# A change to a kernel

A Trainium2 kernel in Tile. Each change is traced through the code before it is run; then its result is given, and at the end why.

## The inputs

From the reference program:

~~~python
D_MODEL = 2048
BATCH = 1
SEQ = 256
DEPTH = 2
N_A_LAYERS = (DEPTH + 1) // 2
N_B_LAYERS = DEPTH - N_A_LAYERS
RET_HEADS = 8
RET_DK = D_MODEL // RET_HEADS
RET_DV = 2 * RET_DK
RET_VDIM = RET_HEADS * RET_DV
RET_CHUNK = 128
ROPE_BASE = 10000.0
GN_EPS = 1e-5
ATT_HEADS = 16
ATT_DH = D_MODEL // ATT_HEADS
MOBA_BLOCK = 256
MOBA_TOPK = 3
MOBA_QCHUNK = 16
REL_BUCKETS = 32
REL_MAX_DIST = 1024
D_FF = 4 * D_MODEL
PLE_DIM = 256
RMS_EPS = 1e-6
NEG_INF = -1e30
kernel_name = "yoco_retention_moba_hybrid"
_drawn_inputs = setup_inputs
def setup_inputs(seed: int = 0) -> dict:
    key = jax.random.key(seed)
    ks = jax.random.split(key, 20)
    f32 = jnp.float32
    def normal(k, shape, fan_in):
        return jax.random.normal(k, shape, f32) * (fan_in ** -0.5)
    def gain(k, shape):
        return 1.0 + 0.02 * jax.random.normal(k, shape, f32)
    ret_cols = 2 * D_MODEL + 2 * RET_VDIM
    return {
        "x": jax.random.normal(ks[0], (BATCH, SEQ, D_MODEL), f32),
        "p": jax.random.normal(ks[1], (DEPTH, BATCH, SEQ, PLE_DIM), f32),
        "ret_norm_g": gain(ks[2], (N_A_LAYERS, D_MODEL)),
        "ret_w_in": normal(ks[3], (N_A_LAYERS, D_MODEL, ret_cols), D_MODEL),
        "ret_w_out": normal(ks[4], (N_A_LAYERS, RET_VDIM, D_MODEL), RET_VDIM),
        "kv_norm_g": gain(ks[5], (D_MODEL,)),
        "w_kv": normal(ks[6], (D_MODEL, 2 * D_MODEL), D_MODEL),
        "att_norm_g": gain(ks[7], (N_B_LAYERS, D_MODEL)),
        "att_w_q": normal(ks[8], (N_B_LAYERS, D_MODEL, D_MODEL), D_MODEL),
        "att_w_o": normal(ks[9], (N_B_LAYERS, D_MODEL, D_MODEL), D_MODEL),
        "rel_bias": 0.5 * jax.random.normal(ks[10], (REL_BUCKETS, ATT_HEADS), f32),
        "mlp_norm_g": gain(ks[11], (DEPTH, D_MODEL)),
        "mlp_w_up": normal(ks[12], (DEPTH, D_MODEL, D_FF), D_MODEL),
        "mlp_w_down": normal(ks[13], (DEPTH, D_FF, D_MODEL), D_FF),
        "ple_norm_g": gain(ks[14], (DEPTH, D_MODEL)),
        "ple_w_up": normal(ks[15], (DEPTH, PLE_DIM, D_MODEL), PLE_DIM),
        "ple_w_gate": normal(ks[16], (DEPTH, D_MODEL, D_MODEL), D_MODEL),
        "final_norm_g": gain(ks[17], (D_MODEL,)),
    }
def setup_inputs(seed=0):
    import zlib
    import numpy as np
    out = dict(_drawn_inputs(seed))
    spreads = {}
    factors = {'kv_norm_g': 8.0,
     'att_norm_g': 8.0,
     'mlp_norm_g': 2.77,
     'ple_norm_g': 42.32,
     'final_norm_g': 8.08}
    for name, (base, spread) in spreads.items():
        noise = np.random.default_rng([zlib.crc32(name.encode()), seed]).standard_normal(out[name].shape)
        drawn = base * np.exp(spread * noise) if base else spread * noise
        out[name] = __import__('jax').numpy.asarray(drawn.astype(out[name].dtype))
    for name, factor in factors.items():
        out[name] = (out[name] * factor).astype(out[name].dtype)
    return out
~~~

## The kernel

This version passes the check below. Parts that the changes do not touch are left out, as marked.

~~~python
import math
import numpy as np
import concourse.bacc as bacc
import concourse.bass as bass
import concourse.tile as tile
from concourse import mybir
from concourse.bass_utils import run_bass_kernel_spmd
F32 = mybir.dt.float32
F32R = mybir.dt.float32r
I32 = mybir.dt.int32
AF = mybir.ActivationFunctionType
ALU = mybir.AluOpType
AX = mybir.AxisListType
P = 128
S = 256
D = 2048
KD = D // P
DEPTH = 2
RH, RDK, RDV = 8, 256, 512
RV = RH * RDV
AH, DH = 16, 128
GH = 4
FF = 4 * D
FH = FF // 2
PD = 256
RMS_EPS = 1e-6
GN_EPS = 1e-5
NEG = -1e30
UC = 1024
LEAD = 4
LOOK = 4
SOON = 3
HOLD = 4
EVERY = 4
WARM = 9
FILL = 5
BR = 32
G_RET, G_MLP0, G_PLE0, G_KV, G_ATT, G_MLP1, G_PLE1, G_FIN = range(8)
def order_a(tiles, per, lead):
    out = [(n, u) for u in range(per) for n in range(lead)]
    return out + [(n, u) for n in range(lead, tiles) for u in range(per)]
def pack(units):
    u = units.reshape(-1, 2, P, UC).transpose(0, 2, 1, 3)
    return u
def cut_a(w, lead):
    k, n = w.shape
    per, tiles = k // UC, n // P
    u = w.reshape(per, 8, P, tiles, P).transpose(3, 0, 2, 1, 4)
    u = u.reshape(tiles, per, P, UC)
    return np.stack([u[a, b] for a, b in order_a(tiles, per, lead)])
def cut_b(w):
    k, n = w.shape
    u = w.reshape(k // 256, 2, P, n // 512, 512).transpose(3, 0, 2, 1, 4)
    return u.reshape(-1, P, UC)
def cut_d(w):
    u = w.reshape(4, 4, P, 2, 2, P).transpose(0, 3, 2, 4, 1, 5)
    return u.reshape(-1, P, UC)
class Core:
    def __init__(self, nc, tc, pools, io):
        self.nc, self.tc, self.io = nc, tc, io
        self.cp, self.wp, self.sp, self.pp = pools
        self.units, self.tasks = [], {}
        self.raws, self.ready = {}, {}
    def unit(self, src, j, mm):
        self.units.append((src, j, mm))
        return len(self.units) - 1
    def at(self, i, fn):
        self.tasks.setdefault(i, []).append(fn)
    def load(self, i):
        if i >= len(self.units):
            return
        src, j, _ = self.units[i]
        if j % 2:
            return
        t = self.wp.tile([P, 2, UC], F32, name=f"raw{i}", tag="raw", bufs=3)
        self.nc.sync.dma_start(t, self.io[src][j // 2])
        self.raws[i] = self.raws[i + 1] = t
    def conv(self, i):
        if i >= len(self.units):
            return
        raw = self.raws.pop(i)[:, self.units[i][1] % 2, :]
        wh = self.wp.tile([P, UC], F32R, name=f"wh{i}", tag="wh", bufs=LOOK + 1)
        wl = self.wp.tile([P, UC], F32R, name=f"wl{i}", tag="wl", bufs=LOOK + 1)
        if i >= 12 and i % EVERY == 1:
            src, j, _ = self.units[i]
            self.nc.scalar.copy(wh, raw)
            self.nc.scalar.activation(wl, wh.bitcast(F32), AF.Copy, scale=-1.0)
            self.nc.gpsimd.dma_start(wl, self.io[src][j // 2, :, j % 2], accum_op=ALU.add)
        else:
            self.split(wh, wl, raw)
        self.ready[i] = (wh, wl)
    def run(self):
        for fn in self.tasks.pop(-1, []):
            fn()
        done = 2
        for i in range(len(self.units)):
            self.load(i + 6)
            while done <= i + (SOON if i < 12 else LOOK):
                self.conv(done)
                done += 1
            wh, wl = self.ready.pop(i)
            self.units[i][2](wh, wl)
            for fn in self.tasks.pop(i, []):
                fn()
        while self.tasks:
            for fn in self.tasks.pop(min(self.tasks)):
                fn()
    def steps(self, i, gen, each=1):
        if not next(gen, True):
            self.at(i + 1, lambda: self.more(i + 1, gen, each))
    def more(self, i, gen, each):
        for _ in range(each):
            if next(gen, True):
                return
        self.at(i + 1, lambda: self.more(i + 1, gen, each))
    def bank(self, name, tag="mm", bufs=4):
        return self.pp.tile([P, 512], F32, name=name, tag=tag, bufs=bufs)
    def aux(self, name):
        return self.bank(name, "aux", 2)
    def slot(self, name, shape=(P, 512), dt=F32):
        return self.sp.tile(list(shape), dt, name=name, tag="s")
    def small(self, name):
        return self.wp.tile([P, S], F32, name=name, tag="small", bufs=6)
    def mm_a(self, ps, wh, wl, rhs, first, last, turned=False):
        mm = self.nc.tensor.matmul
        cut = [slice(k * P, (k + 1) * P) for k in range(8)]
        for low in (True, False) if turned else (False, True):
            for k, c in enumerate(cut):
                end = last and k == 7 and low != turned
                if low:
                    mm(ps[:, S:], wl[:, c], rhs[k][:, :S], start=False, stop=end)
                else:
                    mm(ps, wh[:, c], rhs[k], start=first and k == 0, stop=end)
    def phase_a(self, name, src, base, tiles, per, lead, rhs, evac):
        banks = {}
        for j, (n, u) in enumerate(order_a(tiles, per, lead)):
            def mm(wh, wl, n=n, u=u):
                if u == 0:
                    banks[n] = self.bank(f"{name}{n}")
                self.mm_a(banks[n], wh, wl, [rhs(u * 8 + k) for k in range(8)], u == 0, u == per - 1, u % 2 == 1)
            i = self.unit(src, base + j, mm)
            if u == per - 1:
                self.at(i, lambda n=n, i=i: self.steps(i, evac(n, banks.pop(n)), 2 if n == tiles - 1 else 1))
    def phase_d(self, name, src, rhs, evac):
        banks = {}
        for u in range(4):
            for v in range(2):
                def mm(wh, wl, u=u, v=v):
                    m = self.nc.tensor.matmul
                    for n in (2 * v, 2 * v + 1):
                        if u == 0:
                            banks[n] = self.bank(f"{name}{n}")
                        ps = banks[n]
                        for j in range(4):
                            c, x = slice((4 * (n % 2) + j) * P, (4 * (n % 2) + j + 1) * P), rhs(4 * u + j)
                            m(ps, wh[:, c], x, start=u + j == 0, stop=False)
                            m(ps[:, S:], wl[:, c], x[:, :S], start=False, stop=u == 3 and j == 3)
                            if u + v + n == 0 and j == 1:
                                self.idle(FILL)
                i = self.unit(src, 2 * u + v, mm)
                if u == 3:
                    for n in (2 * v, 2 * v + 1):
                        self.at(i, lambda n=n, i=i: self.steps(i, evac(n, banks.pop(n))))
    def mm_b(self, ps, wh, wl, x, t, j, first, last):
        mm = self.nc.tensor.matmul
        c, a, b = slice(j * 512, (j + 1) * 512), slice(t * P, (t + 1) * P), slice(S + t * P, S + (t + 1) * P)
        mm(ps, x[:, a], wh[:, c], start=first, stop=False)
        mm(ps, x[:, a], wl[:, c], start=False, stop=False)
        mm(ps, x[:, b], wh[:, c], start=False, stop=last)
    def phase_b(self, name, src, base, per, rhs, evac):
        banks = []
        for u in range(per):
            def mm(wh, wl, u=u):
                if u == 0:
                    banks.extend(self.bank(f"{name}{t}_") for t in range(2))
                for j in range(2):
                    for t in range(2):
                        self.mm_b(banks[t], wh, wl, rhs(2 * u + j), t, j, u + j == 0, u == per - 1 and j == 1)
            i = self.unit(src, base + u, mm)
        self.at(i, lambda: evac(banks))
        return i
    def project(self, name, src, base, per, rhs, evac):
        for c in range(KD // 4):
            b = len(self.units)
            self.phase_b(f"{name}{c}_", src, base + c * per, per, rhs, lambda banks, c=c, i=b + per - 1: evac(c, banks, i))
    def split(self, dst_h, dst_l, src):
        self.nc.scalar.copy(dst_h, src)
        self.nc.vector.tensor_sub(dst_l, src, dst_h.bitcast(F32))
    def fold(self, dst, ps):
        self.nc.scalar.copy(dst, ps[:, :S])
        self.nc.vector.tensor_add(dst, dst, ps[:, S:])
    def scaled(self, n, g, src):
        t = self.slot(f"x{g}_{n}", dt=F32R)
        gs = self.g[:, g, n:n + 1]
        self.nc.scalar.activation(t[:, :S], src, AF.Copy, scale=gs)
        self.nc.vector.scalar_tensor_tensor(t[:, S:], src, gs, t[:, :S].bitcast(F32), op0=ALU.mult, op1=ALU.subtract)
        return t
    def square(self, c):
        if c == 0:
            self.ssq = self.cp.tile([P, 2, KD // 4], F32, name="ssq", tag="ssq", bufs=2)
        for t in range(2):
            self.nc.scalar.activation(self.slot("sq"), self.h[c][:, t], AF.Square, accum_out=self.ssq[:, t, c:c + 1])
    def finish(self, c, i, gains):
        self.square(c)
        st = {}
        def turn():
            for a in range(2):
                ps = st[a] = self.aux("xt")
                for b in range(2):
                    for t in range(2):
                        o, f = 2 * b + t, 2 * a + b
                        self.nc.tensor.transpose(ps[:, o * P:(o + 1) * P], self.h[c][:, t, f * P:(f + 1) * P], self.ident)
        def split(f, g, xs):
            n, b = 4 * c + f, f % 2
            xs[n] = self.scaled(n, g, st[f // 2][:, b * S:(b + 1) * S])
        self.at(i + 1, turn)
        for f in range(4):
            self.at(i + 1 + f // 2, lambda f=f: split(f, gains[0], self.xx))
            if len(gains) > 1:
                self.at(i + 3 + f, lambda f=f: split(f, gains[1], self.x2))
    def rsqrt(self, dst, src, eps, n, scale=1.0):
        v = self.nc.vector
        a = self.cp.tile([P, n], F32, name="rs_a", tag="rs_a", bufs=2)
        y = self.cp.tile([P, n], F32, name="rs_y", tag="rs_y", bufs=2)
        w = self.cp.tile([P, n], F32, name="rs_w", tag="rs_w", bufs=2)
        v.tensor_scalar(a, src, scale, eps, op0=ALU.mult, op1=ALU.add)
        v.tensor_single_scalar(y.bitcast(I32), a.bitcast(I32), 1, ALU.logical_shift_right)
        v.tensor_scalar(y.bitcast(I32), y.bitcast(I32), -1, 0x5F3759DF, op0=ALU.mult, op1=ALU.add)
        for c in (3.0, 12.0, 768.0):
            v.tensor_mul(w, y, y)
            v.tensor_mul(w, w, a)
            v.scalar_tensor_tensor(y, w, c, y, op0=ALU.subtract, op1=ALU.mult)
        if dst is None:
            return y
        v.tensor_scalar_mul(dst, y, -1.0 / 8192.0)
    def stats_a(self):
        m = self.cp.tile([P, 2], F32, name="ms", tag="ms", bufs=2)
        self.nc.vector.reduce_sum(m, self.ssq, axis=AX.X)
        self.nc.vector.tensor_scalar_mul(m, m, 1.0 / D)
        self.rn = self.cp.tile([P, 2], F32, name="rn", tag="rn", bufs=2)
        self.rsqrt(self.rn, m, RMS_EPS, 2)
    def stats_b(self):
        ps = self.aux("rb")
        for t in range(2):
            self.nc.tensor.matmul(ps[:, t * P:(t + 1) * P], self.rn[:, t:t + 1].to_broadcast([P, P]), self.ident, start=True, stop=True)
        self.rb = self.cp.tile([P, S], F32, name="rb", tag="rb", bufs=2)
        self.nc.scalar.copy(self.rb, ps[:, :S])
    def start(self):
        nc, cp, io = self.nc, self.cp, self.io
        self.g = cp.tile([P, 8, KD], F32, name="g")
        nc.scalar.dma_start(self.g, io["gains"])
        warm = cp.tile([P, 2], F32, name="warm")
        nc.vector.memset(warm, 0.0)
        nc.scalar.activation(warm, warm, AF.Silu)
        self.warm(WARM)
        self.h = [cp.tile([P, 2, 512], F32, name=f"h{c}") for c in range(KD // 4)]
        self.xt = [self.slot("xt", (P, 2, S)) for _ in range(KD // 2)]
        self.raws[0] = self.raws[1] = raw = self.wp.tile([P, 2, UC], F32, name="raw0", tag="raw", bufs=3)
        first = io["ret_in"][0]
        dma = nc.sync.dma_start
        def load_x(q):
            dma(self.xt[q], io["xt"][:, 2 * q:2 * q + 2])
        load_x(0)
        dma(raw[:, 0, :256], first[:, 0, :256])
        load_x(1)
        dma(raw[:, 0, 256:], first[:, 0, 256:])
        for c in (slice(0, 512), slice(512, 1024)):
            dma(raw[:, 1, c], first[:, 1, c])
        load_x(2)
        load_x(3)
        self.raws[2] = self.raws[3] = raw2 = self.wp.tile([P, 2, UC], F32, name="raw2", tag="raw", bufs=3)
        for v in range(2):
            dma(raw2[:, v], io["ret_in"][1][:, v])
        load_x(4)
        load_x(5)
        self.load(4)
        load_x(6)
        load_x(7)
        self.ident = cp.tile([P, P], F32, name="ident")
        dma(self.ident, io["ident"])
        self.cs = cp.tile([P, 2, S], F32, name="cs")
        dma(self.cs, io["cs"])
        self.xx = {}
        wh = self.wp.tile([P, UC], F32R, name="wh0", tag="wh", bufs=LOOK + 1)
        wl = self.wp.tile([P, UC], F32R, name="wl0", tag="wl", bufs=LOOK + 1)
        for n in range(2):
            self.start_x(n)
        for c in (slice(0, 256), slice(256, 512)):
            self.split(wh[:, c], wl[:, c], raw[:, 0, c])
            if c.start == 0:
                for n in range(2, 4):
                    self.start_x(n)
        self.split(wh[:, 512:], wl[:, 512:], raw[:, 0, 512:])
        self.ready[0] = (wh, wl)
        wh = self.wp.tile([P, UC], F32R, name="wh1", tag="wh", bufs=LOOK + 1)
        wl = self.wp.tile([P, UC], F32R, name="wl1", tag="wl", bufs=LOOK + 1)
        for c in (slice(0, 512), slice(512, 1024)):
            self.split(wh[:, c], wl[:, c], self.raws.pop(1, raw)[:, 1, c])
        self.ready[1] = (wh, wl)
        for n in range(4, 8):
            self.start_x(n)
    def warm(self, n):
        self.zero = self.slot("zero", dt=F32R)
        self.nc.vector.memset(self.zero.bitcast(F32), 0.0)
        self.idle(n)
    def idle(self, n):
        ps = self.bank("warm", "y", 2)
        for _ in range(n):
            self.nc.tensor.matmul(ps, self.zero[:, :P], self.zero, start=True, stop=True)
    def start_x(self, n):
        self.xx[n] = self.scaled(n, G_RET, self.xt[n // 2][:, n % 2])
    def load_h(self, c):
        self.nc.sync.dma_start(self.h[c], self.io["xn"][:, :, c * 512:(c + 1) * 512])
    def rot_tables(self):
        r = self.rb[:, None, :].to_broadcast([P, 2, S])
        self.nc.vector.tensor_mul(self.cs, self.cs, r)
    def rotate(self, raw, name):
        v = self.nc.vector
        t1, t2 = self.slot(name + "c", (P, 2, S)), self.slot(name + "s", (P, 2, S))
# ... lines 320 to 331 left out
    def retention(self):
        nc = self.nc
        mm = nc.tensor.matmul
        self.ot = {}
        first = len(self.units)
        for i in range(2):
            self.at(first + 2 * i, lambda i=i: [self.start_x(n) for n in range(8 + 4 * i, 12 + 4 * i)])
        for c in range(KD // 4):
            self.at(first + 1 + 2 * c, lambda c=c: self.load_h(c))
            self.at(first + 8 + c, lambda c=c: self.square(c))
        self.at(first + 12, self.stats_a)
        self.at(first + 14, self.stats_b)
        self.at(first + 14, self.rot_tables)
        for hd in range(RH):
            b, st = len(self.units), {}
            def dec(st=st, hd=hd):
                st["dec"] = self.cp.tile([P, 384], F32, name=f"dec{hd}", tag="dec", bufs=2)
                nc.sync.dma_start(st["dec"], self.io["decay"][hd])
            self.at(b, dec)
            def evac_qk(n, ps, st=st, hd=hd):
                nm = "qk"[n // 2]
                if n % 2 == 0:
                    st[nm + "r"] = self.slot(nm + "r", (P, 2, S))
                self.fold(st[nm + "r"][:, n % 2], ps)
                yield
                if n % 2:
                    for _ in range(0 if hd else 8):
                        yield
                    st[nm] = self.rotate(st.pop(nm + "r"), nm)
            if hd:
                self.phase_a(f"qk{hd}_", "ret_in", hd * 24, 4, 2, 1, lambda k: self.xx[k], evac_qk)
            else:
                self.phase_d("qk0_", "ret_in", lambda k: self.xx[k], evac_qk)
            def scores(st=st):
# ... lines 366 to 378 left out
                nc.vector.tensor_mul(s, s, st["dec"])
# ... lines 380 to 383 left out
            def evac_v(banks, st=st):
                st["v"] = self.natural(banks, self.rn)
            self.phase_b(f"v{hd}_", "ret_in", hd * 24 + 8, KD // 2, lambda k: self.xx[k], evac_v)
            def values(st=st):
# ... lines 388 to 397 left out
                mv = self.cp.tile([P, 2, 2], F32, name="mv", tag="mv", bufs=2)
                for t in range(2):
                    bs = self.cp.tile([P, 6], F32, name="bs", tag="bs", bufs=2)
                    nc.vector.bn_stats(bs, ys[t])
                    nc.vector.bn_aggr(mv[:, t], bs)
                r = self.cp.tile([P, 2], F32, name="gr", tag="gr", bufs=2)
# ... lines 404 to 410 left out
            def evac_g(banks, st=st):
                for t in range(2):
                    gs = self.slot("gs")
                    nc.scalar.activation(gs, banks[t], AF.Silu, scale=self.rn[:, t:t + 1])
                    nc.vector.tensor_mul(gs, gs, st["y"][t])
                    st["y"][t] = gs
            self.phase_b(f"g{hd}_", "ret_in", hd * 24 + 16, KD // 2, lambda k: self.xx[k], evac_g)
            def turn(st=st, hd=hd):
                for c in range(4):
                    self.ot[hd * 4 + c] = self.slot(f"ot{hd}_{c}", dt=F32R)
# ... lines 421 to 430 left out
        self.project("ret_out", "ret_out", 0, RV // 256, lambda k: self.ot[k], self.add([G_MLP0]))
    def add(self, gains):
        def evac(c, banks, i):
            for t in range(2):
                self.nc.vector.tensor_add(self.h[c][:, t], self.h[c][:, t], banks[t])
            self.finish(c, i, gains)
        return evac
    def natural(self, banks, r):
        hi, lo = [], []
        for t in range(2):
            a, b = self.slot("vh", dt=F32R), self.slot("vl", dt=F32R)
            sc = r[:, t:t + 1]
            self.nc.scalar.activation(a, banks[t], AF.Copy, scale=sc)
            self.nc.vector.scalar_tensor_tensor(b, banks[t], sc, a.bitcast(F32), op0=ALU.mult, op1=ALU.subtract)
            hi.append(a)
            lo.append(b)
        return hi, lo
    def mlp(self, layer, gains):
        nc = self.nc
        st = {}
        def scales():
            self.stats_a()
            st["r2"] = self.cp.tile([P, 2], F32, name="r2", tag="r2", bufs=2)
            nc.vector.tensor_mul(st["r2"], self.rn, self.rn)
        self.at(len(self.units) + 4, scales)
        act = {}
        for half in range(2):
            def evac_up(n, ps, half=half):
                t = self.small("t")
                self.fold(t, ps)
                s = self.small("s2")
                nc.vector.scalar_tensor_tensor(s, t, 0.0, t, op0=ALU.max, op1=ALU.mult)
                act[n] = self.slot(f"a{n}", dt=F32R)
                yield
                self.split(act[n][:, :S], act[n][:, S:], s)
            self.phase_a(f"up{half}_", f"mlp_up{layer}", half * 64, 32, 2, 1 if half else LEAD, lambda k: self.xx[k], evac_up)
            def evac_dn(c, banks, i, half=half):
                for t in range(2):
                    h = self.h[c][:, t]
                    nc.vector.scalar_tensor_tensor(h, banks[t], st["r2"][:, t:t + 1], h, op0=ALU.mult, op1=ALU.add)
                if half:
                    self.finish(c, i, gains)
            self.project(f"dn{half}_", f"mlp_dn{layer}", half * 64, FH // 256, lambda k: act[k], evac_dn)
    def ple(self, layer, gains):
        nc = self.nc
        b = len(self.units)
        st = {"up": {}}
        def hold():
            st["x"], self.xx = self.xx, {}
        self.at(b + 2, hold)
        def load_p():
            st["p"] = self.slot("p", (P, 2, S))
            nc.sync.dma_start(st["p"], self.io["pt"][layer])
        def split_p():
            st["ph"], st["pl"] = self.slot("ph", (P, 2, S), F32R), self.slot("pl", (P, 2, S), F32R)
            self.split(st["ph"], st["pl"], st.pop("p"))
        self.at(b - 10, load_p)
        self.at(b - 6, split_p)
        for c in range(4):
            def mm(wh, wl, c=c):
                for t in range(2):
                    ps = self.bank(f"pu{c}_{t}")
                    for j in range(2):
                        x = st["ph"][:, j, t * P:(t + 1) * P], st["pl"][:, j, t * P:(t + 1) * P]
                        w = wh[:, j * 512:(j + 1) * 512], wl[:, j * 512:(j + 1) * 512]
                        for n, (a, b) in enumerate(((0, 0), (0, 1), (1, 0))):
                            nc.tensor.matmul(ps, x[a], w[b], start=j + n == 0, stop=j == 1 and n == 2)
                    st["up"][c, t] = self.slot(f"pu{c}_{t}")
                    nc.scalar.copy(st["up"][c, t], ps)
            self.unit(f"ple_up{layer}", c, mm)
        self.at(b + 4, self.stats_a)
        def evac(c, banks, i):
            rn = self.rn
            def gate(t):
                s = self.slot("gt")
                nc.scalar.activation(s, banks[t], AF.Sigmoid, scale=rn[:, t:t + 1])
                nc.vector.tensor_mul(s, s, st["up"][c, t])
                nc.vector.tensor_add(self.h[c][:, t], self.h[c][:, t], s)
            def rest():
                gate(1)
                self.finish(c, i + 1, gains)
            gate(0)
            self.at(i + 1, rest)
        if gains != [G_FIN]:
            self.project(f"gt{layer}_", f"ple_gate{layer}", 0, KD // 2, lambda k: st["x"][k], evac)
            return
        self.last(st, f"ple_gate{layer}")
    def last(self, st, src):
        nc = self.nc
        per, hold = KD // 2, HOLD
        b = len(self.units)
        fin = {"ssq": {}}
        def gains():
            for c in range(4):
                fin["g", c] = self.slot(f"gf{c}")
                row = self.io["gfin"]
                nc.sync.dma_start(fin["g", c], bass.AP(tensor=row.tensor, offset=row.offset + c * 512, ap=[[0, P], [1, 512]]))
        self.at(b, gains)
        def flip():
            for c in range(4):
                nc.vector.tensor_scalar_mul(fin["g", c], fin["g", c], -1.0 / 8192.0)
        self.at(b + 4, flip)
        def gate(c, t, bank, cuts=1):
# ... lines 534 to 536 left out
            if c == 0:
                fin["ssq"][t] = self.cp.tile([P, 4 + t], F32, name=f"fssq{t}")
# ... lines 539 to 548 left out
        def evac(c, banks, i):
            if c == 0:
                fin["rn"] = self.rn
            for t in range(2):
                gate(c, t, banks[t])
        for c in range(3):
            self.phase_b(f"gl{c}_", src, c * per, per, lambda k: st["x"][k], lambda banks, c=c: evac(c, banks, 0))
        banks, held = [], []
        def mm(wh, wl, u):
            if u == 0:
                banks.extend(self.bank(f"gl3_{t}_") for t in range(2))
            held.append((u, wh, wl))
            if per - hold <= u < per - 1:
                return
            for t in range(2):
                for v, h, l in held:
                    for j in range(2):
                        self.mm_b(banks[t], h, l, st["x"][2 * v + j], t, j, v + j == 0, v == per - 1 and j == 1)
                if u == per - 1:
                    if t:
                        gate(3, 1, banks[1], 2)
                        for c in (0, 2, 3):
                            scale(0, c)
                        norm(1)
                        for c in (0, 1, 3, 2):
                            scale(1, c)
                    else:
                        gate(3, 0, banks[0])
                        norm(0)
            held.clear()
        def norm(t):
            m = self.cp.tile([P, 1], F32, name=f"fm{t}")
            nc.vector.reduce_sum(m, fin["ssq"][t], axis=AX.X)
            fin["r", t] = self.rsqrt(None, m, RMS_EPS, 1, 1.0 / D)
        def scale(t, c):
            r = fin["r", t]
            h = self.h[c][:, t]
            if (t, c) == (1, 3):
                nc.vector.scalar_tensor_tensor(h, h, r, fin["g", c], op0=ALU.mult, op1=ALU.mult)
            elif c == 0:
                nc.vector.tensor_scalar_mul(h, h, r)
            else:
                nc.scalar.activation(h, h, AF.Copy, scale=r)
            q = nc.scalar if (t, c) == (1, 2) else nc.sync
            q.dma_start(self.io["out"][t * P:(t + 1) * P, c * 512:(c + 1) * 512], h)
        for u in range(per):
            self.unit(src, 3 * per + u, lambda wh, wl, u=u: mm(wh, wl, u))
    def bias_rows(self, i):
        nc, cp, io = self.nc, self.cp, self.io
        st = {}
        def load():
            st["rb"] = cp.tile([33, AH], F32, name="relb")
            nc.vector.memset(st["rb"][32:33], NEG)
            nc.sync.dma_start(st["rb"][:32], io["rel_bias"])
            st["oh"] = self.slot("oh", (33, 384))
            nc.sync.dma_start(st["oh"], io["onehot"])
        def rows():
            ps = self.aux("bv")
            nc.tensor.matmul(ps[:AH, :384], st["rb"], st["oh"], start=True, stop=True)
            st["bv"] = self.slot("bv", (AH, 384))
            nc.vector.tensor_copy(st["bv"], ps[:AH, :384])
        def store():
            nc.scalar.dma_start(io["bvec"], st["bv"][:, None, :].to_broadcast([AH, BR, 384]))
        self.at(i, load)
        self.at(i + 6, rows)
        self.at(i + 8, store)
    def attention(self):
        nc = self.nc
        mm = nc.tensor.matmul
        first = len(self.units)
# ... lines 619 to 621 left out
        def q_scale():
            sc["s"] = self.cp.tile([P, 2], F32, name="qs")
            nc.vector.tensor_scalar_mul(sc["s"], self.rn, DH ** -0.5)
        self.at(first + 8, q_scale)
        self.ot = {}
        for g in range(AH // GH):
            b, st = len(self.units), {}
            def table(st=st, g=g):
                st["T"] = []
                bv = self.io["bvec"]
                for j in range(0, GH, 2):
                    t = self.slot("T", (P, 2, S))
                    for q in range(0, P, BR):
                        src = bass.AP(tensor=bv.tensor, offset=bv.offset + (g * GH + j) * BR * 384 + 127 - q, ap=[[383, BR], [BR * 384, 2], [1, S]])
                        nc.sync.dma_start(t[q:q + BR], src)
                    st["T"] += [t[:, 0], t[:, 1]]
            self.at(b, table)
            def evac_k(n, ps, st=st):
                t = self.small("kt")
                self.fold(t, ps)
                yield
                yield
                nc.vector.tensor_mul(t, t, self.rb)
                x = self.slot("kx", dt=F32R)
                self.split(x[:, :S], x[:, S:], t)
                st["k", n] = x
            def evac_q(n, ps, st=st):
                t = self.small("qt")
                self.fold(t, ps)
                yield
                x = self.slot("qx", dt=F32R)
                self.split(x[:, :S], x[:, S:], t)
                st["q", n] = x
            self.phase_a(f"ak{g}_", "att", g * 24, GH, 2, LEAD if g == 0 else 1, lambda k: self.xx[k], evac_k)
            self.phase_a(f"aq{g}_", "att", g * 24 + 8, GH, 2, 1, lambda k: self.x2[k], evac_q)
            def logits(j, st=st):
# ... lines 658 to 667 left out
                mx = self.cp.tile([P, 2], F32, name="mx", tag="mx", bufs=2)
                sm = self.cp.tile([P, 2], F32, name="sm", tag="sm", bufs=2)
# ... lines 670 to 691 left out
            def evac_v(banks, st=st):
                st["v"] = self.natural(banks, self.rn)
# ... lines 694 to 708 left out
            for j in range(GH):
                self.at(b + 11 + 2 * j, lambda j=j, f=logits: f(j))
                self.at(b + 15 + 2 * j, lambda j=j, f=turn: f(j))
                self.at(b + 25 + j // 2, lambda j=j, f=values: f(j))
        self.project("att_o", "att_o", 0, KD // 2, lambda k: self.ot[k], self.add([G_MLP1]))
def program(nc, io):
    with tile.TileContext(nc) as tc, tc.manual_schedule(), \
            tc.tile_pool(name="const", bufs=1) as cp, tc.tile_pool(name="w", bufs=1) as wp, \
            tc.tile_pool(name="slots", bufs=59) as sp, \
            tc.tile_pool(name="psum", bufs=1, space=bass.MemoryType.PSUM) as pp, \
            tc.tile_pool(name="dram", bufs=1, space=bass.MemoryType.DRAM) as dp:
        io["bvec"] = dp.tile([AH, BR, 384], F32, name="bvec")
        c = Core(nc, tc, (cp, wp, sp, pp), io)
        c.at(-1, c.start)
        c.retention()
        c.x2 = {}
        c.mlp(0, [G_PLE0])
        c.bias_rows(len(c.units) - 30)
        c.ple(0, [G_KV, G_ATT])
        c.attention()
        c.mlp(1, [G_PLE1])
        c.ple(1, [G_FIN])
        c.run()
def shape_constants():
    f = np.float32
    half = RDK // 2
    inv = f(10000.0) ** (-np.arange(half, dtype=f) / f(half))
    ang = np.arange(S, dtype=f)[None, :] * inv[:, None]
    cs = np.stack([np.cos(ang.astype(np.float64)), np.sin(ang.astype(np.float64))], 1).astype(f)
    lg = np.log1p(-np.exp2(-5.0 - np.arange(RH)))
    dist = np.arange(S)[None, :] - np.arange(P)[:, None]
    dec = np.where(dist >= 0, np.exp(np.maximum(dist, 0)[None] * lg[:, None, None]), 0.0) / 16.0
    dec = np.concatenate([dec, dec[:, :, :P]], 2).astype(f)
    n = np.maximum(255 - np.arange(384), 0)
# ... lines 743 to 747 left out
    return dict(cs=cs, decay=dec, onehot=onehot, ident=np.eye(P, dtype=f))
def kernel(x, p, ret_norm_g, ret_w_in, ret_w_out, kv_norm_g, w_kv, att_norm_g, att_w_q, att_w_o,
# ... lines 750 to 752 left out
    gains = np.stack([arr(g) for g in (ret_norm_g[0], mlp_norm_g[0], ple_norm_g[0], kv_norm_g, att_norm_g[0],
                                       mlp_norm_g[1], ple_norm_g[1], final_norm_g)])
    w_in, w_kv, w_q = arr(ret_w_in)[0], arr(w_kv), arr(att_w_q)[0]
    parts = []
    for h in range(RH):
        q, k = h * RDK, D + h * RDK
        v, g = 2 * D + h * RDV, 2 * D + RV + h * RDV
        qk = np.concatenate([w_in[:, q:q + RDK], w_in[:, k:k + RDK]], 1)
        parts += [cut_a(qk, 1) if h else cut_d(qk), cut_b(w_in[:, v:v + RDV]), cut_b(w_in[:, g:g + RDV])]
    data = {"ret_in": pack(np.concatenate(parts))}
    parts = []
    for g in range(AH // GH):
        c = slice(g * GH * DH, (g + 1) * GH * DH)
        parts += [cut_a(w_kv[:, :D][:, c], LEAD if g == 0 else 1), cut_a(w_q[:, c], 1), cut_b(w_kv[:, D:][:, c])]
    data["att"] = pack(np.concatenate(parts))
    data["ret_out"] = pack(cut_b(arr(ret_w_out)[0]))
    data["att_o"] = pack(cut_b(arr(att_w_o)[0]))
    for i in range(DEPTH):
        up, dn = arr(mlp_w_up)[i], arr(mlp_w_down)[i]
        data[f"mlp_up{i}"] = pack(np.concatenate([cut_a(up[:, :FH], LEAD), cut_a(up[:, FH:], 1)]))
        data[f"mlp_dn{i}"] = pack(np.concatenate([cut_b(dn[:FH]), cut_b(dn[FH:])]))
        data[f"ple_up{i}"] = pack(cut_b(arr(ple_w_up)[i]))
        data[f"ple_gate{i}"] = pack(cut_b(arr(ple_w_gate)[i]))
    data["xt"] = x[0].T.reshape(KD, P, S).transpose(1, 0, 2)
    data["xn"] = x[0].reshape(2, P, D).transpose(1, 0, 2)
    data["gfin"] = arr(final_norm_g)[None]
    data["pt"] = p[:, 0].transpose(0, 2, 1).reshape(DEPTH, 2, P, S).transpose(0, 2, 1, 3)
    data["gains"] = gains.reshape(8, KD, P).transpose(2, 0, 1)
    data["rel_bias"] = rel_bias
    data.update(shape_constants())
    data = {k: np.ascontiguousarray(a) for k, a in data.items()}
    nc = bacc.Bacc("TRN2", target_bir_lowering=False, num_devices=1, dynamic_dma_scratch_size=1024)
    io = {k: nc.dram_tensor(k, a.shape, F32, kind="ExternalInput").ap() for k, a in data.items()}
    io["out"] = nc.dram_tensor("out", (S, D), F32, kind="ExternalOutput").ap()
    program(nc, io)
    r = run_bass_kernel_spmd(nc, [data], core_ids=[0])
    return np.ascontiguousarray(r.results[0]["out"])[None]
~~~

## The check

Each version is built for the chip and then run in the instruction-level simulator with its race detector on. The run must end, and the outputs must be finite and agree with the reference within bounds. A version can fail by a data race, a semaphore race, a deadlock, NaN or inf, wrong values, a read of memory that it has not written, or a refusal by the build. The simulator fills memory that was never written with NaN and refuses most reads of bytes that still belong to an earlier tile. Tile gives a tile its slot at its first write; tiles of one tag take their slots in the order in which the code first writes them, while other ready work may be reordered; a deadlock over slots is found when the kernel is built.

## Change 1, to the kernel above

~~~diff
--- before.py
+++ after.py
@@ -31,10 +31,12 @@
 LOOK = 4
 SOON = 3
 HOLD = 4
-EVERY = 4
 WARM = 9
 FILL = 5
 BR = 32
+FAST = (2, 4, 6, 9, 11, 13)
+RAWS = 3
+RING = 3
 G_RET, G_MLP0, G_PLE0, G_KV, G_ATT, G_MLP1, G_PLE1, G_FIN = range(8)
 def order_a(tiles, per, lead):
     out = [(n, u) for u in range(per) for n in range(lead)]
@@ -52,6 +54,9 @@
     k, n = w.shape
     u = w.reshape(k // 256, 2, P, n // 512, 512).transpose(3, 0, 2, 1, 4)
     return u.reshape(-1, P, UC)
+def cut_s(w):
+    u = w.reshape(-1, 2, P, 2, 512).transpose(0, 1, 3, 2, 4).reshape(-1, 4, P, 512)[:, [0, 3, 2, 1]]
+    return u.reshape(-1, 2, 2, P, 512).transpose(0, 1, 3, 2, 4).reshape(-1, P, UC)
 def cut_d(w):
     u = w.reshape(4, 4, P, 2, 2, P).transpose(0, 3, 2, 4, 1, 5)
     return u.reshape(-1, P, UC)
@@ -59,47 +64,54 @@
     def __init__(self, nc, tc, pools, io):
         self.nc, self.tc, self.io = nc, tc, io
         self.cp, self.wp, self.sp, self.pp = pools
-        self.units, self.tasks = [], {}
-        self.raws, self.ready = {}, {}
+        self.units, self.slots, self.tasks = [], [], {}
+        self.pairs, self.prep, self.loaded, self.spent = [], [], 0, 0
+    def begin(self, src, pair):
+        s = {"first": len(self.units), "pair": len(self.pairs)}
+        self.pairs.append({"src": src, "pair": pair})
+        self.slots.append(s)
+        return s
     def unit(self, src, j, mm):
-        self.units.append((src, j, mm))
-        return len(self.units) - 1
+        i = len(self.units)
+        if j % 2 == 0:
+            self.begin(src, j // 2)
+        s = self.slots[-1]
+        if i > 1:
+            self.prep.append((i - (SOON if i < 12 + SOON else LOOK), lambda: self.narrow(s, j % 2)))
+        self.units.append(lambda: mm(s["h"][:, j % 2], s["l"][:, j % 2]))
+        return i
     def at(self, i, fn):
         self.tasks.setdefault(i, []).append(fn)
-    def load(self, i):
-        if i >= len(self.units):
-            return
-        src, j, _ = self.units[i]
-        if j % 2:
-            return
-        t = self.wp.tile([P, 2, UC], F32, name=f"raw{i}", tag="raw", bufs=3)
-        self.nc.sync.dma_start(t, self.io[src][j // 2])
-        self.raws[i] = self.raws[i + 1] = t
-    def conv(self, i):
-        if i >= len(self.units):
-            return
-        raw = self.raws.pop(i)[:, self.units[i][1] % 2, :]
-        wh = self.wp.tile([P, UC], F32R, name=f"wh{i}", tag="wh", bufs=LOOK + 1)
-        wl = self.wp.tile([P, UC], F32R, name=f"wl{i}", tag="wl", bufs=LOOK + 1)
-        if i >= 12 and i % EVERY == 1:
-            src, j, _ = self.units[i]
-            self.nc.scalar.copy(wh, raw)
-            self.nc.scalar.activation(wl, wh.bitcast(F32), AF.Copy, scale=-1.0)
-            self.nc.gpsimd.dma_start(wl, self.io[src][j // 2, :, j % 2], accum_op=ALU.add)
-        else:
-            self.split(wh, wl, raw)
-        self.ready[i] = (wh, wl)
+    def load(self, p):
+        t = p["raw"] = self.wp.tile([P, 2, UC], F32, name="raw", tag="raw", bufs=RAWS)
+        self.nc.sync.dma_start(t, self.io[p["src"]][p["pair"]])
+    def loads(self):
+        while self.loaded < min(len(self.pairs), self.spent + RAWS):
+            self.load(self.pairs[self.loaded])
+            self.loaded += 1
+    def operand(self, s):
+        for n in "hl":
+            s[n] = self.wp.tile([P, 2, UC], F32R, name=f"w{n}", tag=f"w{n}", bufs=RING)
+    def narrow(self, s, u):
+        raw = self.pairs[s["pair"]]["raw"]
+        if u == 0:
+            self.operand(s)
+        self.split(s["h"][:, u], s["l"][:, u], raw[:, u])
+        self.spent += u
+    def wide(self, s, src, n):
+        self.operand(s)
+        h, l = (s[x].rearrange("p a b -> p (a b)")[:, :n] for x in "hl")
+        self.split(h, l, src.rearrange("p a b -> p (a b)")[:, :n])
     def run(self):
         for fn in self.tasks.pop(-1, []):
             fn()
-        done = 2
-        for i in range(len(self.units)):
-            self.load(i + 6)
-            while done <= i + (SOON if i < 12 else LOOK):
-                self.conv(done)
-                done += 1
-            wh, wl = self.ready.pop(i)
-            self.units[i][2](wh, wl)
+        self.prep.reverse()
+        for i, mm in enumerate(self.units):
+            self.loads()
+            while self.prep and self.prep[-1][0] <= i:
+                self.prep.pop()[1]()
+                self.loads()
+            mm()
             for fn in self.tasks.pop(i, []):
                 fn()
         while self.tasks:
@@ -120,7 +132,7 @@
     def slot(self, name, shape=(P, 512), dt=F32):
         return self.sp.tile(list(shape), dt, name=name, tag="s")
     def small(self, name):
-        return self.wp.tile([P, S], F32, name=name, tag="small", bufs=6)
+        return self.wp.tile([P, S], F32, name=name, tag="small", bufs=4)
     def mm_a(self, ps, wh, wl, rhs, first, last, turned=False):
         mm = self.nc.tensor.matmul
         cut = [slice(k * P, (k + 1) * P) for k in range(8)]
@@ -239,12 +251,15 @@
         self.nc.vector.tensor_scalar_mul(m, m, 1.0 / D)
         self.rn = self.cp.tile([P, 2], F32, name="rn", tag="rn", bufs=2)
         self.rsqrt(self.rn, m, RMS_EPS, 2)
-    def stats_b(self):
+    def spread(self, r):
         ps = self.aux("rb")
         for t in range(2):
-            self.nc.tensor.matmul(ps[:, t * P:(t + 1) * P], self.rn[:, t:t + 1].to_broadcast([P, P]), self.ident, start=True, stop=True)
-        self.rb = self.cp.tile([P, S], F32, name="rb", tag="rb", bufs=2)
-        self.nc.scalar.copy(self.rb, ps[:, :S])
+            self.nc.tensor.matmul(ps[:, t * P:(t + 1) * P], r[:, t:t + 1].to_broadcast([P, P]), self.ident, start=True, stop=True)
+        rb = self.cp.tile([P, S], F32, name="rb", tag="rb", bufs=1)
+        self.nc.scalar.copy(rb, ps[:, :S])
+        return rb
+    def stats_b(self):
+        self.rb = self.spread(self.rn)
     def start(self):
         nc, cp, io = self.nc, self.cp, self.io
         self.g = cp.tile([P, 8, KD], F32, name="g")
@@ -255,7 +270,7 @@
         self.warm(WARM)
         self.h = [cp.tile([P, 2, 512], F32, name=f"h{c}") for c in range(KD // 4)]
         self.xt = [self.slot("xt", (P, 2, S)) for _ in range(KD // 2)]
-        self.raws[0] = self.raws[1] = raw = self.wp.tile([P, 2, UC], F32, name="raw0", tag="raw", bufs=3)
+        raw = self.wp.tile([P, 2, UC], F32, name="raw0", tag="raw", bufs=RAWS)
         first = io["ret_in"][0]
         dma = nc.sync.dma_start
         def load_x(q):
@@ -268,21 +283,23 @@
             dma(raw[:, 1, c], first[:, 1, c])
         load_x(2)
         load_x(3)
-        self.raws[2] = self.raws[3] = raw2 = self.wp.tile([P, 2, UC], F32, name="raw2", tag="raw", bufs=3)
+        raw2 = self.pairs[1]["raw"] = self.wp.tile([P, 2, UC], F32, name="raw2", tag="raw", bufs=RAWS)
         for v in range(2):
             dma(raw2[:, v], io["ret_in"][1][:, v])
         load_x(4)
         load_x(5)
-        self.load(4)
+        self.load(self.pairs[2])
+        self.loaded, self.spent = 3, 1
         load_x(6)
         load_x(7)
         self.ident = cp.tile([P, P], F32, name="ident")
         dma(self.ident, io["ident"])
-        self.cs = cp.tile([P, 2, S], F32, name="cs")
+        self.cs = self.slot("cs", (P, 2, S))
         dma(self.cs, io["cs"])
         self.xx = {}
-        wh = self.wp.tile([P, UC], F32R, name="wh0", tag="wh", bufs=LOOK + 1)
-        wl = self.wp.tile([P, UC], F32R, name="wl0", tag="wl", bufs=LOOK + 1)
+        s = self.slots[0]
+        self.operand(s)
+        wh, wl = s["h"][:, 0], s["l"][:, 0]
         for n in range(2):
             self.start_x(n)
         for c in (slice(0, 256), slice(256, 512)):
@@ -291,12 +308,9 @@
                 for n in range(2, 4):
                     self.start_x(n)
         self.split(wh[:, 512:], wl[:, 512:], raw[:, 0, 512:])
-        self.ready[0] = (wh, wl)
-        wh = self.wp.tile([P, UC], F32R, name="wh1", tag="wh", bufs=LOOK + 1)
-        wl = self.wp.tile([P, UC], F32R, name="wl1", tag="wl", bufs=LOOK + 1)
+        wh, wl = s["h"][:, 1], s["l"][:, 1]
         for c in (slice(0, 512), slice(512, 1024)):
-            self.split(wh[:, c], wl[:, c], self.raws.pop(1, raw)[:, 1, c])
-        self.ready[1] = (wh, wl)
+            self.split(wh[:, c], wl[:, c], raw[:, 1, c])
         for n in range(4, 8):
             self.start_x(n)
     def warm(self, n):
@@ -345,7 +359,7 @@
         for hd in range(RH):
             b, st = len(self.units), {}
             def dec(st=st, hd=hd):
-                st["dec"] = self.cp.tile([P, 384], F32, name=f"dec{hd}", tag="dec", bufs=2)
+                st["dec"] = self.slot("dec", (P, 384))
                 nc.sync.dma_start(st["dec"], self.io["decay"][hd])
             self.at(b, dec)
             def evac_qk(n, ps, st=st, hd=hd):
@@ -445,39 +459,153 @@
             hi.append(a)
             lo.append(b)
         return hi, lo
+    def sweep(self, name, src, first, pairs, x, done, rest):
+        banks, left = {}, {}
+        tags = {"P1": "y", "P5": "y", "Q6": "aux", "Q7": "aux"}
+        def add(s, ops):
+            for bank, _, _ in ops:
+                left[bank] = left.get(bank, 0) + 1
+            def mm():
+                h, l = (s[n].rearrange("p a (b c) -> p (a b) c", b=2) for n in "hl")
+                m = self.nc.tensor.matmul
+                for bank, which, j in ops:
+                    start = bank not in banks
+                    if start:
+                        banks[bank] = self.bank(f"{name}{bank}_", *((tags[bank], 2) if bank in tags else ()))
+                    left[bank] -= 1
+                    ps, (xh, xl) = banks[bank], x(*which)
+                    m(ps, xh, h[:, j], start=start, stop=False)
+                    m(ps, xh, l[:, j], start=False, stop=False)
+                    m(ps, xl, h[:, j], start=False, stop=left[bank] == 0)
+            self.units.append(mm)
+            return len(self.units) - 1
+        for q in range(pairs):
+            a, b, due = 2 * q, 2 * q + 1, self.slots[-1]["first"]
+            s = self.begin(src, first + q)
+            if q in FAST:
+                last = q
+                add(s, [("C01", (q, "S4"), 1), ("C00", (b, 0), 2), ("P1", (a, 0), 0)])
+                t = {"first": len(self.units), "pair": s["pair"]}
+                self.slots.append(t)
+                e = add(t, [("P5", (q, "S1"), 0), ("Q6", (q, "S2"), 1), ("C10", (b, 1), 2), ("Q7", (q, "S3"), 3)])
+                self.prep.append((due, lambda s=s, t=t: self.sums(s, t)))
+                self.prep.append((due, lambda s=s: self.corner(s)))
+                self.prep.append((s["first"], lambda t=t: self.wide(t, t["t"], 2 * UC)))
+            else:
+                for r in range(2):
+                    i = add(s, [(f"C{r}{c}", (k, r), j) for c, ks in ((0, ((a, 0), (b, 2))), (1, ((a, 3), (b, 1)))) for k, j in ks])
+                self.prep.append((due, lambda s=s: self.whole(s)))
+        self.at(i - 1, lambda: done(banks, 0, i))
+        self.at(i, lambda: done(banks, 1, i))
+        for n, fn in enumerate(rest(banks)):
+            self.at(e + 1 + n, fn)
+    def whole(self, s):
+        self.wide(s, self.pairs[s["pair"]]["raw"], 2 * UC)
+        self.spent += 1
+    def corner(self, s):
+        self.wide(s, self.pairs[s["pair"]]["raw"], 3 * UC // 2)
+        self.spent += 1
+    def sums(self, s, t):
+        v = self.nc.vector
+        t["t"] = self.wp.tile([P, 2, UC], F32, name="tsum", tag="tsum")
+        r, o = (z.rearrange("p a (b c) -> p (a b) c", b=2) for z in (self.pairs[s["pair"]]["raw"], t["t"]))
+        v.tensor_add(o[:, 0::3], r[:, 0:2], r[:, 3:4].to_broadcast([P, 2, 512]))
+        v.tensor_add(o[:, 1], o[:, 0], r[:, 1])
+        v.tensor_add(o[:, 2], o[:, 1], r[:, 2])
     def mlp(self, layer, gains):
         nc = self.nc
+        v = nc.vector
         st = {}
-        def scales():
-            self.stats_a()
-            st["r2"] = self.cp.tile([P, 2], F32, name="r2", tag="r2", bufs=2)
-            nc.vector.tensor_mul(st["r2"], self.rn, self.rn)
-        self.at(len(self.units) + 4, scales)
-        act = {}
+        b = len(self.units)
+        def rows():
+            self.stats_b()
+            st["rb"] = self.rb
+        self.at(b + 4, self.stats_a)
+        self.at(b + 6, rows)
+        act, sums, pair = {}, {}, {}
+        def x(k, t):
+            if isinstance(t, str):
+                h, l = sums[k]
+                c = {"S3": 0, "S1": 1, "S2": 2, "S4": 3}[t]
+                c = slice(c * P, (c + 1) * P)
+                return h[:, c], l[:, c]
+            z = act[k]
+            if k // 2 in FAST and k % 2 == 0:
+                return z[:, 0], z[:, 1]
+            return z[:, t * P:(t + 1) * P], z[:, S + t * P:S + (t + 1) * P]
+        def combine(q):
+            z = pair.pop(q).rearrange("p a (b c) -> p (a b) c", b=2)
+            f = self.slot("sf", (P, 4, P))
+            v.tensor_sub(f[:, 0:2], z[:, 0::3], z[:, 1:2].to_broadcast([P, 2, P]))
+            v.tensor_add(f[:, 2], f[:, 1], z[:, 0])
+            v.tensor_sub(f[:, 3], z[:, 2], f[:, 2])
+            sums[q] = h, l = self.slot("sh", dt=F32R), self.slot("sl", dt=F32R)
+            self.split(h, l, f.rearrange("p a b -> p (a b)"))
         for half in range(2):
             def evac_up(n, ps, half=half):
-                t = self.small("t")
+                q = n // 2
+                if n % 2 == 0:
+                    pair[q] = self.slot("t", (P, 2, S))
+                t = pair[q][:, n % 2]
                 self.fold(t, ps)
-                s = self.small("s2")
-                nc.vector.scalar_tensor_tensor(s, t, 0.0, t, op0=ALU.max, op1=ALU.mult)
-                act[n] = self.slot(f"a{n}", dt=F32R)
-                yield
-                self.split(act[n][:, :S], act[n][:, S:], s)
+                for _ in range(4 if half == 0 and n < LEAD else 1):
+                    yield
+                v.scalar_tensor_tensor(t, t, 0.0, st["rb"], op0=ALU.max, op1=ALU.mult)
+                nc.scalar.activation(t, t, AF.Square)
+                if q in FAST and n % 2 == 0:
+                    j = FAST.index(q)
+                    if j % 2 == 0:
+                        st["c"] = self.slot("ac", (P, 4, P), F32R)
+                    act[n] = st["c"][:, 2 * (j % 2):2 * (j % 2) + 2]
+                    self.split(act[n][:, 0], act[n][:, 1], t[:, :P])
+                else:
+                    act[n] = self.slot(f"a{n}", dt=F32R)
+                    self.split(act[n][:, :S], act[n][:, S:], t)
+                if n % 2:
+                    if q not in FAST:
+                        pair.pop(q)
+                        return
+                    yield
+                    combine(q)
             self.phase_a(f"up{half}_", f"mlp_up{layer}", half * 64, 32, 2, 1 if half else LEAD, lambda k: self.xx[k], evac_up)
-            def evac_dn(c, banks, i, half=half):
-                for t in range(2):
-                    h = self.h[c][:, t]
-                    nc.vector.scalar_tensor_tensor(h, banks[t], st["r2"][:, t:t + 1], h, op0=ALU.mult, op1=ALU.add)
-                if half:
-                    self.finish(c, i, gains)
-            self.project(f"dn{half}_", f"mlp_dn{layer}", half * 64, FH // 256, lambda k: act[k], evac_dn)
+            def done(banks, t, i, g, half=half):
+                for c in range(2):
+                    h = self.h[2 * g + c][:, t]
+                    v.tensor_add(h, h, banks[f"C{t}{c}"])
+                if half and t:
+                    for c in range(2):
+                        self.finish(2 * g + c, i + 2 * c, gains)
+            def rest(banks, g):
+                z = {}
+                def h(t, c):
+                    return self.h[2 * g + c][:, t]
+                def one():
+                    z["q"], z["u"] = self.slot("q"), self.slot("u")
+                    nc.scalar.copy(z["q"], banks["P1"])
+                    v.tensor_add(h(0, 0), h(0, 0), z["q"])
+                def two():
+                    v.tensor_sub(z["q"], z["q"], banks["Q6"])
+                    v.tensor_add(z["u"], z["q"], banks["P5"])
+                    v.tensor_sub(h(0, 1), h(0, 1), z["u"])
+                def three():
+                    v.tensor_add(z["q"], z["q"], banks["Q7"])
+                    v.tensor_add(h(1, 0), h(1, 0), z["q"])
+                def four():
+                    v.tensor_add(z["q"], z["q"], banks["P5"])
+                    v.tensor_sub(h(1, 1), h(1, 1), z["q"])
+                return [one, two, three, four]
+            src, n = f"mlp_dn{layer}", FH // 256
+            for g in range(2):
+                self.sweep(f"dn{half}{g}_", src, (half * 2 + g) * n, n, x, lambda banks, t, i, g=g, done=done: done(banks, t, i, g),
+                           lambda banks, g=g, rest=rest: rest(banks, g))
     def ple(self, layer, gains):
         nc = self.nc
         b = len(self.units)
         st = {"up": {}}
         def hold():
-            st["x"], self.xx = self.xx, {}
-        self.at(b + 2, hold)
+            self.xx = {}
+        self.at(b + 2, lambda: st.update(x=self.xx))
+        self.at(b + 11, hold)
         def load_p():
             st["p"] = self.slot("p", (P, 2, S))
             nc.sync.dma_start(st["p"], self.io["pt"][layer])
@@ -770,7 +898,8 @@
     for i in range(DEPTH):
         up, dn = arr(mlp_w_up)[i], arr(mlp_w_down)[i]
         data[f"mlp_up{i}"] = pack(np.concatenate([cut_a(up[:, :FH], LEAD), cut_a(up[:, FH:], 1)]))
-        data[f"mlp_dn{i}"] = pack(np.concatenate([cut_b(dn[:FH]), cut_b(dn[FH:])]))
+        parts = [cut_s(dn[:FH, :1024]), cut_s(dn[:FH, 1024:]), cut_s(dn[FH:, :1024]), cut_s(dn[FH:, 1024:])]
+        data[f"mlp_dn{i}"] = pack(np.concatenate(parts))
         data[f"ple_up{i}"] = pack(cut_b(arr(ple_w_up)[i]))
         data[f"ple_gate{i}"] = pack(cut_b(arr(ple_w_gate)[i]))
     data["xt"] = x[0].T.reshape(KD, P, S).transpose(1, 0, 2)
~~~

### Trace

1. The diff, in order.
   - Constants: EVERY goes; FAST, RAWS = 3 and RING = 3 arrive. `cut_s` reorders `mlp_dn` blocks.
   - Core: `units`, `slots`, `pairs`, `prep`; `wh`/`wl` become [P,2,UC] with 3 buffers; the accumulating DMA goes.
   - `small` goes from 6 to 4 buffers, `rb` from 2 to 1; `cs` and `dec` move to tag `s`.
   - `sweep`: banks C00..C11 on tag `mm`, P1 and P5 on `y`, Q6 and Q7 on `aux`; new tile `tsum`.
   - `mlp`: activations scaled by `rb`, sums of blocks in tag `s`, tasks `done` and `rest`.
   - `ple`: `hold` is split between b+2 and b+11. Host: `cut_s`.

2. Block order and algebra. `[:, [0, 3, 2, 1]]` gives raw blocks r0=W00, r1=W11, r2=W10, r3=W01. `sums` gives o0=W00+W01, o3=W11+W01, o1=o0+W11, o2=o1+W10. In `combine`, z0=a00, z1=a10, z2=a01, z3=a11, so S3=a00-a10, S1=a11-a10, S2=S1+a00, S4=a01-S2. Then C01 = S4·W11 - P1 + Q6 - P5: W11 gets a01-S2+S2=a01, W01 gets S2-S1=a00, W00 gets -a00+S2-S1=0. C10 = a11·o2 + P1 - Q6 + Q7: W00 gets a11+a00-S2=a10, W10 gets a11, and W01 and W11 get a11-S2+S3=0. C11 = -P1+Q6-Q7-P5: W01 gets a10, W11 gets a11. C00 = P1 + a01·W10. The algebra closes.

3. Is `st["rb"]` set before use? `rows` runs at b+6. Tile n=0 ends at unit b+4 and yields four times, resuming at b+8. The square of relu(t)·rb equals relu(t)²·rb². Closed.

4. Space. Pool `w`: raw 24576, wh 24576, wl 24576, small 4096, tsum 8192, sum 86016. Slots: 59·2048=120832. Const: h 16384, g 512, ident 512, rb 1024, and about 1.1 KiB of small tiles. The sum is about 226,400 bytes of 229,376; taking 1024 of scratch off leaves 228,352. It fits, with about 2 KB spare.

5. Slots of tag `s` in half 0. xx holds 16; activations hold 32-6+3=29; sums hold 12; that makes 57. At q=15 one `t` makes 58. In the sweep `q` and `u` make 59, exactly the pool. Tight, but not over. Retention's peak with `cs` and `dec` lies partly in omitted lines and stays unjudged.

6. Operands: the `y` and `aux` banks in a sweep. P1 and P5 take both `y` banks, and `one` to `four` read them. Each VectorE op of `rest` has at most one PSUM input: `one` first copies P1 to SBUF. That matters because the Trainium skill (PSUM) says a VectorE instruction given two PSUM tensor inputs reads the second as zeros. Closed.

7. Order at the last unit. FAST ends at 13, so e is the second unit of q=13 and i=e+4. `four` is registered at e+4=i, after `self.at(i, lambda: done(banks, 1, i))`. In half 1 `done` calls `finish`, whose first line is `self.square(c)`. So the squares of `h[2g+1][:, 1]` are taken before `v.tensor_sub(h(1, 1), h(1, 1), z["q"])`. The mean square for rows 128..255 then misses the six fast pairs' contribution in chunks 1 and 3. This is a value fault that reaches the gate's `rn`; its size against the bounds is uncertain, since the gate's large gain saturates most sigmoids.

8. Who else uses tag `aux` during a sweep? `aux` has 2 banks. A sweep writes Q6 and Q7 first in the second unit of q=2, offset 5 (q=0: 0,1; q=1: 2,3; q=2: 4,5). Each accumulates until q=13, second unit, offset 27. Q6 is read last by `two` at offset 29 and Q7 by `three` at offset 30. So both banks are held from offset 5 until at least 29. `turn` of the preceding sweep's `finish` runs at i+1 and i+3, offsets 0 and 2, with its splits done by offset 3. Those close before offset 5.

9. `bias_rows` is the other user. `program` calls `c.bias_rows(len(c.units) - 30)` straight after `c.mlp(0, ...)`. The last sweep has 16·2=32 units, so it starts at len-32 and the call lands at offset 2. `self.at(i + 6, rows)` is offset 8. `rows` begins with `ps = self.aux("bv")` and a matmul into it. At offset 8 Q6 and Q7 hold both banks.

10. Could `bv` be written later, once Q6 is free? In issue order the TensorE stands at the `bv` matmul, while Q6's remaining matmuls (offsets 9 to 27) come behind it. That is a cycle. Suppose the builder lets the ready matmuls pass the blocked one. Then `nc.vector.tensor_copy(st["bv"], ps[:AH, :384])` still waits for `ps`, and `st["bv"] = self.slot("bv", (AH, 384))` is a tile of tag `s` whose first write is this copy. Tiles of one tag are first written in code order. `one`, at offset 28, writes `z["q"]`, also of tag `s` and later in the code, so it must follow the write of `st["bv"]`.

11. The chain: `st["bv"]` needs PSUM tile `bv`; `bv` needs Q6 (or Q7) released; Q6's release needs `two`, which does `v.tensor_sub(z["q"], z["q"], banks["Q6"])`; that needs `z["q"]` written by `one`; and that first write must follow `st["bv"]`. Q7 is no escape: `three` reads the same `z["q"]` as well. The cycle closes with or without reordering. The older `mlp` had no long-lived `aux` tile at this point, only the short transposes of `finish`, so the -30 offset was harmless there.

12. Remaining places. `ple`: `x` is bound at b+2 to the same dict that splits at b+2 and b+3 still fill, and `hold` at b+11 comes before the gate's own splits. Weight ring of 3 pairs: `prep` for a pair is queued at the due unit of the slot before it, so at most three are wanted. Neither adds a fault.

13. Ranking. The slot cycle over `aux` and `s` in layer 0's last sweep is certain on every schedule and is met when the kernel is built, ahead of any value. The stale squares of step 7 would show only in a run. The forecast is a deadlock found by the build.

Verdict before the run: it deadlocks (chance of passing: 4 in 100).

### Result

The version deadlocked.

~~~text
DeadlockException: Deadlock detected!
Tile raw_10839 (needed by I-10840, InstDMACopy from kernel.py::87) is waiting for a slot of tag 'raw' (without tag= or offset=, a tile's tag is its name) of pool 'w' (bufs=3); all of that tag's slots are held by raw_10696, raw_10767, raw_10792.
Tile bv_10831 (needed by I-10832, InstMatmult from kernel.py::735) is waiting for a slot of tag 'aux' of pool 'psum' (bufs=2); all of that tag's slots are held by dn11_Q6__10773, dn11_Q7__10780.
If the tiles on a line above must be live at the same time, raise bufs= for their tag or give some of them another tag.
  line 916, in kernel: program(nc, io)
  line 843, in program: with tile.TileContext(nc) as tc, tc.manual_schedule(), \
~~~

## Trying a fix

Steps 8 to 11: `bv_10831`, needed by I-10832, waits while `dn11_Q6__10773` and `dn11_Q7__10780` hold both `aux` banks. `raw_10839` is stuck behind it. `rows` must run outside the sweep and before the gate's transposes. Step 7's late `four` needs moving too.

~~~diff
--- before.py
+++ after.py
@@ -496,8 +496,8 @@
                     i = add(s, [(f"C{r}{c}", (k, r), j) for c, ks in ((0, ((a, 0), (b, 2))), (1, ((a, 3), (b, 1)))) for k, j in ks])
                 self.prep.append((due, lambda s=s: self.whole(s)))
+        for n, fn in enumerate(rest(banks)):
+            self.at(e + 1 + n, fn)
         self.at(i - 1, lambda: done(banks, 0, i))
         self.at(i, lambda: done(banks, 1, i))
-        for n, fn in enumerate(rest(banks)):
-            self.at(e + 1 + n, fn)
     def whole(self, s):
         self.wide(s, self.pairs[s["pair"]]["raw"], 2 * UC)
@@ -852,5 +852,5 @@
         c.x2 = {}
         c.mlp(0, [G_PLE0])
-        c.bias_rows(len(c.units) - 30)
+        c.bias_rows(len(c.units))
         c.ple(0, [G_KV, G_ATT])
         c.attention()
~~~

With b the first unit of `ple`, `rows` runs at b+6: the transposes of `finish` are split by b+3 and the gate's start at b+13. The store at b+8 precedes `table` at b+36. `oh` and `bv` join tag `s` as the activations leave. `four` now precedes `square`. The risks left are attention's unprinted lines with four `small` buffers, the 2 KB of spare space and the numerical bounds; none looks likely to fail. Chance of passing: 85 in 100.

The patched version passed the check.

The run confirms that the build now ends and the values agree; the patched version was not run on a chip. The move removes the slot cycle; `load`, `rows` and `store` of `bias_rows` run 30 units later than before, outside the last sweep. The swap of `four` before `square` was not tested alone. "`rows` must run outside the sweep" is too strong: at offset 4, before `Q6` is first written, both `aux` banks are free. Nor must `rows` come before the gate's transposes: those hold the `aux` banks only until their splits, and the deadline is that `store` precedes `table`.

## Why change 1 failed

The rule, from the setting, is that a tile needs a free slot of its tag at its first write. Steps 8 to 11 give the cycle.

The second fault of step 7 has another rule: Tile takes a read and a write of the same bytes in program order, so a `square` issued ahead of `four` would read the old `h` without any race being reported.

On a chip. The build stops while the instructions are being ordered, so no program exists and nothing reaches a chip.

The trace in hindsight. Steps 8 and 9 decided it, and their numbers hold. Two side remarks are false. Step 6 says of `P1` and `P5` that "`one` to `four` read them"; of the banks, `three` reads only `banks["Q7"]`. Step 12 says that the `prep` of a pair is queued at the unit of the slot before it. That is so in a sweep, but `unit` queues each half `LOOK` = 4 units ahead (`SOON` = 3 at the start), so among ordinary pairs the first half is prepared during the slot two before. Its count of at most three pairs still holds there. Step 10's reordering case rested on a supposition that was not needed. The trace did not foresee the `raw` line. The patched version also moves `four` ahead of `square`, so its pass does not show whether the bounds would have caught step 7's fault. The pass does bear out the closures of steps 2 to 4. Step 5 left retention's slot peak open on omitted lines; the pass settles that it builds.

To carry over. When a change makes accumulators hold every bank of a PSUM tag across many units, list each task that runs in those units, one placed by a fixed offset included, and check whether it first writes a tile of that tag before the accumulators' last readers are issued.
